# A change to a kernel

A Trainium2 kernel in raw Bass. Each change is traced through the code before it is run; then its result is given, and at the end why.

## The inputs

From the reference program:

~~~python
D_MODEL = 1024
BATCH = 1
SEQ = 256
DEPTH = 2
CHUNK = 64
HEAD_DIM = 64
N_Q_HEADS = 8
N_KV_HEADS = 2
ATTN_WIDTH = N_Q_HEADS * HEAD_DIM
KV_WIDTH = N_KV_HEADS * HEAD_DIM
WINDOW = 128
WINDOW_CHUNKS = WINDOW // CHUNK
ROPE_DIM = HEAD_DIM // 4
ROPE_THETA = 500000.0
CONV_WIDTH = D_MODEL // 2
CONV_KERNEL = 31
SSM_WIDTH = D_MODEL // 2
SSM_GROUP = 16
SSM_GROUPS = SSM_WIDTH // SSM_GROUP
SSM_STATE = 64
N_BRANCH = 3
D_FF = -(-8 * D_MODEL // (3 * 256)) * 256
EPS = 1e-6
DT_MIN = 1e-3
DT_MAX = 1e-1
NEG_INF = -1e30
OFF_K = ATTN_WIDTH
OFF_V = OFF_K + KV_WIDTH
OFF_CA = OFF_V + KV_WIDTH
OFF_CB = OFF_CA + CONV_WIDTH
OFF_SU = OFF_CB + CONV_WIDTH
OFF_G = OFF_SU + SSM_WIDTH
IN_WIDTH = OFF_G + N_BRANCH * D_MODEL
kernel_name = "hybrid_swa_conformer_s5_adaln_trunk"
~~~

The reference program's inputs, by name, type and shape:

~~~text
x: float32 [1, 256, 1024]
c: float32 [1, 1024]
positions: int32 [1, 256]
w_mod: float32 [2, 1024, 6144]
b_mod: float32 [2, 6144]
norm1_g: float32 [2, 1024]
w_in: float32 [2, 1024, 5376]
attn_sinks: float32 [2, 8]
w_attn_o: float32 [2, 512, 1024]
conv_dw_w: float32 [2, 31, 512]
conv_dw_b: float32 [2, 512]
conv_ln_g: float32 [2, 512]
conv_ln_b: float32 [2, 512]
conv_pw_w: float32 [2, 512, 1024]
ssm_a_re: float32 [2, 32, 64]
ssm_a_im: float32 [2, 32, 64]
ssm_log_dt: float32 [2, 32]
ssm_b_re: float32 [2, 32, 64, 16]
ssm_b_im: float32 [2, 32, 64, 16]
ssm_c_re: float32 [2, 32, 16, 64]
ssm_c_im: float32 [2, 32, 16, 64]
ssm_d: float32 [2, 512]
ssm_glu_a: float32 [2, 512, 1024]
ssm_glu_b: float32 [2, 512, 1024]
w_out: float32 [2, 1024, 1024]
norm2_g: float32 [2, 1024]
w_ffn_in: float32 [2, 1024, 5632]
w_ffn_out: float32 [2, 2816, 1024]
final_norm_g: float32 [1024]
~~~

## The kernel

This version passes the check below. Parts that the changes do not touch are left out, as marked.

~~~python
from contextlib import ExitStack
import numpy as np
import concourse.bass as bass
from concourse import mybir
ALU = mybir.AluOpType
ACT = mybir.ActivationFunctionType
F32 = mybir.dt.float32
F32R = mybir.dt.float32r
I32 = mybir.dt.int32
AX_X = mybir.AxisListType.X
P = 128
D = 1024
T = 256
DEPTH = 2
DK = D // P
# ... lines 16 to 25 left out
GROUP = 16
# ... lines 27 to 29 left out
FK = DFF // P
# ... lines 31 to 56 left out
NAMES = block_names()
NB = len(NAMES)
AT = {name: i for i, name in enumerate(NAMES)}
# ... lines 60 to 62 left out
    kind, n = name
    return TILES if kind in SINGLE or kind in PAIRED and n % 2 else 1
UNIT0 = [sum(n_units(NAMES[j]) for j in range(i)) for i in range(NB + 1)]
UNITS = UNIT0[NB]
NF = FK // 2
WIDE = range(AT[("glb", 0)], AT[("wo", 0)])
def plan_banks():
    bank_of, before, owner = {}, {}, {}
# ... lines 71 to 73 left out
        for i, (kind, n) in enumerate(NAMES):
# ... lines 75 to 96 left out
SCORES_AT = {19 + 3 * r: r for r in range(4)}
PROBS_AT = {t + PROBS_LAG: r for t, r in SCORES_AT.items()}
ATTEND_AT = {t + PROBS_LAG + 1: r for t, r in SCORES_AT.items()}
# ... lines 100 to 108 stand in the diff
BEFORE_NORM = (AT[("wo", 3)], NB - 1)
MIX_TURN_AT = {2 * AT[("cp", 1)] + 1: (0, 1), 2 * AT[("wo", 0)]: (2,), 2 * AT[("wo", 0)] + 1: (3,)}
PREP_AT = AT[("fg", 1)]
ACC_AT = {i: (1, ng, NORM_MODS + n) for ng, places in enumerate(((41, 42, 43, 44, 46, 47), (53, 56, 58, 59, 61, 62)))
          for n, i in enumerate(places)}
# ... lines 114 to 120 stand in the diff
C_SPREAD_AT = [{3: 0, 4: 1}, {PREP_AT + 15: 0, PREP_AT + 17: 1}]
TAPS_AT = [11, 2 * (PREP_AT + 19)]
DECAY_AT = [12, 2 * (PREP_AT + 20)]
# ... lines 124 to 148 left out
    for mi in range(1, DEPTH * NB):
# ... lines 150 to 152 left out
    count, slot_of, landed, after = [0] * N_RAW, {}, {}, {}
# ... lines 154 to 177 left out
class Steps:
    def __init__(self, sem):
        self.sem, self.n = sem, 0
    def __call__(self, ins):
        self.n += 1
        ins.then_inc(self.sem, 1)
        return self.n
def trunk(nc, A, out):
    with ExitStack() as ctx:
        def sb(name, shape, dt=F32):
            return ctx.enter_context(nc.sbuf_tensor(name, shape, dt))
        def sem(name):
            return ctx.enter_context(nc.semaphore(name))
        bank = [ctx.enter_context(nc.psum_tensor(f"bank{n}", [P, 512], F32)) for n in range(8)]
        b_mod, b_y = bank[2], bank[3]
        b_z = bank[4:8]
        b_out = bank[4:6]
        b_s, b_t = bank[6], bank[7]
        raw = [sb(f"raw{n}", [P, 2048]) for n in range(N_RAW)]
        whi = [sb(f"whi{n}", [P, 2048], F32R) for n in range(N_HI)]
# ... lines 198 to 205 stand in the diff
        blo = sb("blo", [P, 4, T], F32R)
        blx = sb("blx", [P, 2 * STEPS * CT * P])
# ... lines 208 to 226 left out
        tmp = sb("tmp", [P, 2, T])
# ... lines 228 to 234 left out
        ident = sb("ident", [P, P])
        ones = sb("ones", [P, P])
# ... lines 237 to 254 left out
        bn = yc[:, 0:2, :].rearrange("p a (s i) -> p a s i", i=GROUP)
# ... lines 256 to 280 left out
        s_b = [sem(f"b_landed{l}") for l in range(DEPTH)]
# ... lines 282 to 287 left out
        s_hi, s_unit, s_modused, s_modacc = sem("hi_ready"), sem("unit_ready"), sem("mod_weights_used"), sem("mod_accumulated")
        s_lo = {"pool": sem("lo_ready_pool"), "dve": sem("lo_ready_dve")}
        s_dve, s_act = sem("dve_step"), sem("act_step")
        s_out = sem("out_stored")
        ldt_spread, vec_tr, vec_cp, c_tr, silu_c, c_ready = (
            sem(n) for n in "ldt_spread vec_tr vec_cp c_tr silu_c c_ready".split())
        g_row, row_zero, s_bias, mod_row, mod_tr, mod_ready, scale_ready, g_ready = (
            sem(n) for n in "g_row row_zero bias_landed mod_row mod_tr mod_ready scale_ready g_ready".split())
        sq_ready, rb_ready, rms_ready, diag_ready, xt_ready, rinv_spread, rinv_copied, h_full, hhi_ready, hlo_ready = (
            sem(n) for n in "sq_ready rb_ready rms_ready diag_ready xt_ready rinv_spread rinv_copied h_full hhi_ready hlo_ready".split())
        mixed, mixt_ready, wo_read, fo_read, s_final_g = (
            sem(n) for n in "mixed mixt_ready wo_read fo_read final_g_landed".split())
        u_ready, z_ready, z_used, s_ready, y_ready, y_used, ys_hi, ys_lo = (
            sem(n) for n in "u_ready z_ready z_used s_ready y_ready y_used ys_hi ys_lo".split())
        qk_ready, rot_ready, rope_ready, vt_ready, v_ready = (
            sem(n) for n in "qk_ready rot_ready rope_ready vt_ready v_ready".split())
        sc_ready, mx_ready, ex_ready, den_ready, pr_ready, pt_ready, pt_copied, pv_ready, at_copied, at_hi, at_lo = (
            sem(n) for n in "sc_ready mx_ready ex_ready den_ready pr_ready pt_ready pt_copied pv_ready at_copied at_hi at_lo".split())
        sigb_ready, uc_ready, first_tap, conv_ready, csum_ready, mean_ready, cent_ready, csq_ready, cvar_ready, cstd_ready, cnorm_ready, csilu_ready, c_hi, c_lo = (
# ... lines 307 to 314 stand in the diff
            sem(n) for n in "pos_copied rope_ang rope_sin tab_ang tab_sin tab_ready".split())
        wo_half, fin_pool, fin_ready, scaled_pool, fin_act, fin_dve = (
            sem(n) for n in "wo_half fin_pool fin_ready scaled_pool fin_act fin_dve".split())
        w_in, w_ffn_in = A["w_in"], A["w_ffn_in"]
# ... lines 319 to 322 left out
        def turned_x(n, k):
            b = (1, 3, 4, 5) if n and n % 2 == 0 else (4, 5, 6, 7)
            return bank[b[k // 2]][:, (k % 2) * T:(k % 2 + 1) * T]
        def rinv_bank(n):
# ... lines 327 to 332 stand in the diff
        block = ctx.enter_context(nc.Block())
        def spread_gate(eng, l, ng):
            eng.wait_ge(s_ready, 2 * l + 2)
            eng.wait_ge(ys_lo, l + 1)
            eng.wait_ge(g_row, 16 * (2 * l + ng))
            eng.dma_start(g1 if ng == 1 else g2, gate_row[2 * l + ng - 1].rearrange("(o n) -> o n", o=1).to_broadcast([P, D])).then_inc(g_ready, 16)
        def store_gate(eng, l, ng):
            eng.wait_ge(mod_row, 3 * l + ng + 1)
            r = 64 * (ng - 1)
            eng.dma_start(gate_row[2 * l + ng - 1].rearrange("(q n) -> q n", q=2), modrow[r:r + 64:32, :]).then_inc(g_row, 16)
        def small_vectors(eng, l):
            for r0, n, name in ((R_N1, 8, "norm1_g"), (R_N2, 8, "norm2_g"), (R_DWB, 4, "conv_dw_b"),
                                (R_LNG, 4, "conv_ln_g"), (R_LNB, 4, "conv_ln_b"), (R_D, 4, "ssm_d")):
                eng.dma_start(rows[r0:r0 + n, :], A[name][l].rearrange("(r c) -> r c", c=P)).then_inc(s_rows[l], 16)
            for r0, name in ((R_ARE, "ssm_a_re"), (R_AIM, "ssm_a_im")):
                eng.dma_start(rows[r0:r0 + ST, :], A[name][l].rearrange("(s g) n -> s (g n)", g=2)).then_inc(s_rows[l], 16)
            eng.dma_start(ldt[:, :], A["ssm_log_dt"][l].rearrange("(s g) -> s g", g=2)).then_inc(s_rows[l], 16)
# ... lines 350 to 358 stand in the diff
        def load_x(eng):
            for j in range(2):
                eng.dma_start(x[:, j, :], A["x"][0, j * P:(j + 1) * P, :]).then_inc(s_x, 16)
        def load_bias(eng, l, ng):
            eng.dma_start(modrow[0:P:32, :],
                          A["b_mod"][l, ng * MODC:(ng + 1) * MODC].rearrange("(q n) -> q n", q=4)).then_inc(s_bias, 16)
        def late_constants(eng):
            eng.dma_start(rot[:, :], A["c_rot"]).then_inc(s_const2, 16)
            eng.dma_start(posi, A["positions"].to_broadcast([P, T])).then_inc(s_const2, 16)
            eng.dma_start(sink[:, :, :], A["attn_sinks"].rearrange("(o l) q -> o l q", o=1).to_broadcast([P, DEPTH, NQ])).then_inc(s_const2, 16)
        @block.sync
        def _(sp):
            sp.dma_start(crow[:, :], A["c"].rearrange("b (r c) -> (b r) c", c=P)).then_inc(s_c, 16)
            sp.dma_start(ident[:, :], A["c_ident"]).then_inc(s_const, 16)
            sp.dma_start(consts[:, :], A["c_small"]).then_inc(s_const, 16)
            def main(l, i, dst):
# ... lines 375 to 390 left out
                if kind in ("cp", "gla", "glb"):
                    w = A[{"cp": "conv_pw_w", "gla": "ssm_glu_a", "glb": "ssm_glu_b"}[kind]]
                    return [(k4, by_k(w, l)[:, :, n * 512:(n + 1) * 512])]
                if kind in ("fg", "fu"):
                    c0 = n * BC + (DFF if kind == "fu" else 0)
                    return [(k8, by_k(w_ffn_in, l)[:, :, c0:c0 + BC])]
                return [(dst.rearrange("p (k n) -> p k n", k=2), by_k(A["w_ffn_out"], l)[:, 2 * n:2 * n + 2, :])]
            for item in ITEMS:
                if item == ITEMS[1]:
# ... lines 400 to 406 stand in the diff
                was = AFTER.get(item)
                if was and was[0] == "main":
                    e = lo_engine(was[2])
                    sp.wait_ge(s_lo[e], LO_NO[(was[1], was[2])] + 1)
                elif was in ACC_NO:
                    sp.wait_ge(s_modacc, ACC_NO[was] + 1)
                elif was:
                    sp.wait_ge(s_modused, mod_no(was) + 1)
                dst, landed, _ = landed_in(item)
                if item[0] == "mod":
# ... lines 417 to 421 left out
                    if k == 6 and (l, ng) != (0, 0):
                        sp.wait_ge(mod_tr, 3 * l + ng)
                        load_bias(sp, l, ng)
                    sp.dma_start(dst, A["w_mod"][l, k * P:(k + 1) * P, ng * MODC:(ng + 1) * MODC]).then_inc(landed, 16)
                else:
                    if item[1:] == (0, AT[("gc", 3)]) and DEPTH > 1:
                        sp.wait_ge(gl_read, 4)
                        small_vectors(sp, 1)
                        load_taps(sp, 1)
                    for d, src in main(item[1], item[2], dst):
                        sp.dma_start(d, src).then_inc(landed, 16)
# ... lines 433 to 439 stand in the diff
                        spread_gate(sp, DEPTH - 1, 2)
                    if item[1:] == (DEPTH - 1, AT[("fg", 0)]):
                        sp.wait_ge(s_ready, 2 * DEPTH)
                        sp.dma_start(final_g, A["final_norm_g"].rearrange("(o n) -> o n", o=1).to_broadcast([P, D])).then_inc(s_final_g, 16)
            for j, c, done, value in ((0, 0, scaled_pool, 1), (0, 1, fin_act, 1), (1, 1, fin_dve, 1), (1, 0, fin_act, 2)):
                sp.wait_ge(done, value)
                sp.dma_start(out[0, j * P:(j + 1) * P, c * 512:(c + 1) * 512], gates[:, j, c * 512:(c + 1) * 512]).then_inc(s_out, 16)
            sp.wait_ge(s_out, 64)
        @block.tensor
        def _(pe):
            mm = nc.tensor.matmul
# ... lines 451 to 495 left out
            def keep_busy(o, n):
                for _ in range(n):
                    mm(o[:, 0:P], ident[:, :], ones[:, :], start=True, stop=True, skip_group_check=True)
# ... lines 499 to 513 left out
            def spread_rinv(n, t):
# ... lines 515 to 517 left out
                mm(rinv_bank(n)[:, t * P:(t + 1) * P], ones[:, :], rinv[:, t * P:(t + 1) * P], start=True, stop=True,
                   skip_group_check=True).then_inc(rinv_spread, 1)
# ... lines 520 to 625 left out
            def prep_round(l, n):
                b = n - 2
                if b < 0:
                    pe.wait_ge(c_twice, l + 1)
                else:
                    pe.wait_ge(bc_src, 2 * l + b // STEPS + 1)
                if l and n == 0:
                    pe.wait_ge(tap_cp, l + 1)
                elif l:
                    pe.wait_ge(bc_cp, ROUNDS * l + n)
                elif n >= 2:
                    pe.wait_ge(bc_cp, n - 1)
                elif n:
                    pe.wait_ge(mod_ready, 1)
                else:
                    pe.wait_ge(vec_cp, 1)
                for k in range(CT):
                    if b < 0:
                        src = csrc[:, n, k, :]
                    else:
                        t = b % STEPS
                        src = bsrc[b // STEPS][:, ST * t + 4 * k:ST * t + 4 * k + 4, :].rearrange("p s i -> p (s i)")
                    last = nc.tensor.transpose(round_bank(l, n)[:, k * P:(k + 1) * P], src, ident[:, :])
                last.then_inc(bc_tr, 1)
# ... lines 650 to 674 left out
            def main_block(l, i, middle):
                kind, n = NAMES[i]
                mi = l * NB + i
                W, V = whi[mi % N_HI], wlo[mi % N_LO]
                if mi:
# ... lines 680 to 682 left out
                w8 = [w[:, :].rearrange("p (k n) -> p k n", k=DK) for w in (W, V)]
                w4 = [w[:, :].rearrange("p (k n) -> p k n", k=4) for w in (W, V)]
                if n == 0 and kind in ("su", "fg"):
# ... lines 686 to 697 stand in the diff
                                mm(o[:, c * T:(c + 1) * T], w8[1][:, k, c * P:(c + 1) * P], hhi[:, k, :], start=False, stop=False, skip_group_check=True)
                    for k in range(DK):
                        pe.wait_ge(hlo_ready, h0 + k + 1)
                        for c in range(2):
                            last = mm(o[:, c * T:(c + 1) * T], w8[0][:, k, c * P:(c + 1) * P], hlo[:, k, :], start=False, stop=(k == DK - 1),
                                      skip_group_check=True)
                    last.then_inc(s_unit, 1)
                elif kind in SINGLE:
                    if n == 0 and kind != "gla":
                        pe.wait_ge({"ao": at_lo, "cp": c_lo, "glb": ys_lo}[kind], l + 1)
                    for t in range(TILES):
# ... lines 709 to 712 left out
                        last.then_inc(s_unit, 1)
# ... lines 714 to 737 left out
                elif kind == "fo":
                    pe.wait_ge(act_lo, l * NF + n + 1)
                    if n < NF - 2:
# ... lines 741 to 744 left out
                        last.then_inc(s_unit, 1)
                    elif n == NF - 2:
                        for tile in range(3):
                            ffn_out(mi, n, tile)
                            if tile == 1:
                                middle()
                    else:
                        ffn_out(mi, n, 0).then_inc(ffn_sum, 1)
                        ffn_out(mi, n, 1).then_inc(ffn_sum, 1)
                        middle()
                        ffn_out(mi - 1, n - 1, 3).then_inc(s_unit, 1)
                        ffn_out(mi, n, 2).then_inc(ffn_sum, 1)
                        ffn_out(mi, n, 3).then_inc(s_unit, 1)
                else:
                    o = unit_bank(l, i)
                    for c in range(2):
                        for k in range(DK):
                            st = [w[:, k, c * P:(c + 1) * P] for w in w8]
                            last = hi_lo(o[:, c * T:(c + 1) * T], st[0], st[1], hhi[:, k, :], hlo[:, k, :], k == 0, k == DK - 1)
                        if c == 0:
                            middle()
                    last.then_inc(s_unit, 1)
            def small_columns(l):
                pe.wait_ge(s_rows[l], 16 * N_ROWS)
                pe.wait_ge(ldt_spread, l + 1)
                if l:
                    pe.wait_ge(rinv_copied, 2 * l)
# ... lines 772 to 817 left out
            nc.tensor.transpose(b_mod[:, 0:DK], crow[:, :], ident[0:DK, 0:DK]).then_inc(c_tr, 1)
            for k in range(DK):
# ... lines 820 to 827 left out
                    for t in range(TILES):
                        spread_rinv(0, t)
# ... lines 830 to 836 stand in the diff
                if n == 0:
                    return
# ... lines 839 to 878 left out
        def _(pool):
# ... lines 880 to 890 left out
            for l in range(DEPTH):
                for i in range(NB):
                    if lo_engine(i) != "pool":
                        continue
                    mi = l * NB + i
# ... lines 896 to 909 left out
        def _(act):
            step = Steps(s_act)
            fn = nc.scalar.activation
            def halves(ap):
                return ap.rearrange("p (c t) -> p c t", c=2)
# ... lines 915 to 922 left out
            def unit(l, i, n=0):
                act.wait_ge(s_unit, l * UNITS + UNIT0[i] + n + 1)
                return bank[BANK_OF[(l, i, n)]][:, :]
# ... lines 926 to 949 left out
            def norm_hi(n, k0, k1):
                shift = M_SH2 if n % 2 else M_SH1
                for k in range(k0, k1):
                    act.wait_ge(h_full, DK * n + k + 1)
                    fn(hhi[:, k, :], h[:, k, :], ACT.Identity, bias=modv[:, shift + k:shift + k + 1]).then_inc(hhi_ready, 1)
            def rinv_copy(n):
                act.wait_ge(rinv_spread, TILES * (n + 1))
                fn(rinv_rows[:, :], rinv_bank(n)[:, 0:T], ACT.Copy).then_inc(rinv_copied, 1)
            def mix_hi(l, g):
# ... lines 959 to 967 stand in the diff
                fn(pw[:, 4], pw[:, 1], ACT.Sin, scale=PI_LOW).then_inc(prep_sin, 1)
            def round_copy(l, n):
                act.wait_ge(bc_tr, ROUNDS * l + n + 1)
                src = round_bank(l, n)[:, :]
                if n >= 2:
                    a, t = divmod(n - 2, STEPS)
                    fn(bl[:, a, t], src.rearrange("p (c n) -> p c n", c=CT), ACT.Copy).then_inc(bc_cp, 1)
                else:
                    if n == 0:
                        act.wait_ge(ct_zero, l + 1)
                    for g in range(2):
                        r = slice(HEAD * g, HEAD * (g + 1))
                        c = round_bank(l, n)[r, :].rearrange("p (s g o) -> p s g o", s=ST, g=2)[:, :, g, :]
                        fn(ct[r, n, :, GROUP * g:GROUP * (g + 1)], c, ACT.Copy, scale=(1.0, -1.0)[n])
                        last = fn(cc[r, n, :, :], c, ACT.Copy, scale=(1.0, -1.0)[n])
                    last.then_inc(bc_cp, 1)
# ... lines 984 to 1044 left out
            def att_hi(l):
                act.wait_ge(at_copied, 4 * (l + 1))
                act.wait_ge(s_unit, used(l * NB + AT[("gla", 1)]))
                fn(bhi[:, :, :], att, ACT.Copy).then_inc(at_hi, 1)
# ... lines 1049 to 1059 stand in the diff
                last.then_inc(csilu_ready, 1)
                act.wait_ge(csilu_ready, l + 1)
                act.wait_ge(s_unit, used(l * NB + AT[("ao", 1)]))
                fn(bhi[:, :, :], yc[:, :, :], ACT.Copy).then_inc(c_hi, 1)
# ... lines 1064 to 1067 left out
            def post(l, i):
# ... lines 1069 to 1073 left out
                elif kind == "q":
                    fn(qT[:, two, :], halves(unit(l, i)), ACT.Copy).then_inc(qk_ready, 1)
# ... lines 1076 to 1079 left out
                elif kind == "cb":
                    if 2 * l + n:
                        act.wait_ge(uc_ready, 2 * l + n)
                    fn(tmp[:, :, :], halves(unit(l, i)), ACT.Sigmoid).then_inc(sigb_ready, 1)
                elif kind in ("ga", "gc", "gs"):
# ... lines 1085 to 1087 left out
                    for t in range(TILES):
                        act.wait_ge(s_unit, l * UNITS + UNIT0[i] + t + 1)
# ... lines 1090 to 1094 left out
                        fn(gates[:, t, u * 512:(u + 1) * 512], bank[BANK_OF[(l, i - 1, t)]][:, :], ACT.Sigmoid).then_inc(gate_ready, 1)
                elif kind == "glb":
                    for t in range(TILES):
                        b = unit(l, i, t)
                        if n:
# ... lines 1100 to 1110 stand in the diff
                elif kind == "fu":
                    act.wait_ge(act_ready, l * NF + n + 1)
                    if n >= 2:
                        act.wait_ge(s_unit, used(l * NB + AT[("fo", n - 2)]))
                    a = 2 * (n % 2)
                    fn(bhi[:, a:a + 2, :], gate[:, a:a + 2, :], ACT.Copy).then_inc(act_hi, 1)
            def side(l, t):
                if t - 2 in SCORES_AT:
# ... lines 1119 to 1127 left out
                if t in SCORES_AT:
                    softmax_exp(l, SCORES_AT[t])
                if t == ATT_SPLIT_AT:
# ... lines 1131 to 1137 stand in the diff
                for g in MIX_TURN_AT.get(t, ()):
                    mix_hi(l, g)
                if l == 0 and t in ROUND_AT[0]:
                    for n in ROUND_AT[0][t]:
                        round_copy(0, n)
# ... lines 1143 to 1152 left out
            act.dma_start(iota[:, :], A["c_iota"]).then_inc(s_iota, 16)
            act.wait_ge(row_zero, 1)
            load_bias(act, 0, 0)
            act.wait_ge(c_tr, 1)
            fn(cact[:, :], b_mod[:, 0:DK], ACT.Silu).then_inc(silu_c, 1)
# ... lines 1158 to 1169 stand in the diff
                    if i in BEFORE_NORM:
                        fn(unused[:, :], consts[:, 7:8], ACT.Sqrt)
                    if i < NB - 1:
                        hi(l * NB + i + AHEAD)
                    else:
                        for p in range(4):
# ... lines 1176 to 1189 stand in the diff
                                b_spread(nl, B_SPREAD_AT[nl][i])
                            if i in C_SPREAD_AT[nl]:
                                c_spread(nl, C_SPREAD_AT[nl][i])
                    if NAMES[i] == ("wo", 3):
                        rinv_copy(2 * l + 1)
                        norm_hi(2 * l + 1, 0, DK)
# ... lines 1196 to 1204 left out
        def _(dve):
# ... lines 1206 to 1213 left out
            def halves(ap):
                return ap.rearrange("p (c t) -> p c t", c=2)
            def flat(ap):
                return ap[:, :, :].rearrange("p a b -> p (a b)")
            def lo(mi, half=None):
                if mi >= DEPTH * NB or lo_engine(mi % NB) != "dve":
                    return
                dve.wait_ge(s_hi, mi + 1)
                if mi >= N_LO:
                    dve.wait_ge(s_unit, used(mi - N_LO))
                n = slice(0, 2048) if half is None else slice(1024 * half, 1024 * half + 1024)
                part = V.tensor_tensor(wlo[mi % N_LO][:, n], raw[SLOT[("main", *divmod(mi, NB))]][:, n], whi[mi % N_HI][:, n].bitcast(F32),
                                       ALU.subtract)
                if half != 0:
                    part.then_inc(s_lo["dve"], 1)
            def unit(l, i, n=0):
                dve.wait_ge(s_unit, l * UNITS + UNIT0[i] + n + 1)
                return bank[BANK_OF[(l, i, n)]][:, :]
# ... lines 1232 to 1238 left out
            EARLY = ("ao", "cp", "gla", "wo")
# ... lines 1240 to 1246 left out
            def discretize(l):
                a_re, a_im = ssm_a(l)
                k = STEPS + 1
                dve.wait_ge(prep_exp, l + 1)
                step(tt(dr, dt, a_re, ALU.mult))
                then(tt(th, dt, a_im, ALU.mult))
                then(reduce_angle(ang, th, turn))
                then(V.tensor_scalar(turns, ang, 1.0 / TWO_PI, None, ALU.mult))
                steps = bcast(iota[:, NC:NC + k], ST)
                step(tt(pw[:, 0], steps, over_steps(dr).to_broadcast([P, k, ST]), ALU.mult))
                then(tt(pw[:, 1], steps, over_steps(turns).to_broadcast([P, k, ST]), ALU.mult))
                then(V.tensor_scalar(pw[:, 5], pw[:, 1], ROUND, ROUND, ALU.add, ALU.subtract))
                tt(pw[:, 1], pw[:, 1], pw[:, 5], ALU.subtract).then_inc(prep_ang, 1)
                then(tt(d1, a_re, a_re, ALU.mult))
                then(tt(d2, a_im, a_im, ALU.mult))
                then(tt(d1, d1, d2, ALU.add))
                then(V.reciprocal(d2, d1))
            def b_factor(l):
                a_re, a_im = ssm_a(l)
                dve.wait_ge(prep_sin, l + 1)
                then(tt(pw[:, 4], pw[:, 4], pw[:, 4], ALU.mult))
                then(V.tensor_scalar(pw[:, 4], pw[:, 4], -2.0, 1.0, ALU.mult, ALU.add))
                step(tt(p_re, pw[:, 2], pw[:, 4], ALU.mult))
                then(tt(p_im, pw[:, 2], pw[:, 3], ALU.mult))
                nim = p_im[:, 1, :]
                then(V.tensor_scalar(nre, p_re[:, 1, :], 1.0, None, ALU.subtract))
                step(tt(t1, nre, a_re, ALU.mult))
                then(tt(t2, nim, a_im, ALU.mult))
                then(tt(t1, t1, t2, ALU.add))
                then(tt(fre, t1, d2, ALU.mult))
                step(tt(t1, nim, a_re, ALU.mult))
                then(tt(t2, nre, a_im, ALU.mult))
                then(tt(t1, t1, t2, ALU.subtract))
                then(tt(fim, t1, d2, ALU.mult))
                f = [over_steps(x).to_broadcast([P, STEPS, ST]) for x in (fre, fim)]
                g_re, g_im, g = pw[:, 7, 0:STEPS], pw[:, 8, 0:STEPS], pw[:, 0, 0:STEPS]
                step(tt(g_re, p_re[:, 0:STEPS], f[0], ALU.mult))
                then(tt(g, p_im[:, 0:STEPS], f[1], ALU.mult))
                then(tt(g_re, g_re, g, ALU.subtract))
                step(tt(g_im, p_re[:, 0:STEPS], f[1], ALU.mult))
                then(tt(g, p_im[:, 0:STEPS], f[0], ALU.mult))
                then(tt(g_im, g_im, g, ALU.add))
# ... lines 1289 to 1367 left out
            def root(n, t):
                dve.wait_ge(rms_ready, TILES * n + t + 1)
                last = V.reciprocal(rt[:, t:t + 1], rt[:, t:t + 1])
                if n < 2 * DEPTH:
                    then(last)
                    last = V.tensor_scalar(rinv[:, t * P:(t + 1) * P], ident[:, :], rt[:, t:t + 1], None, ALU.mult)
                last.then_inc(diag_ready, 1)
# ... lines 1375 to 1414 left out
            def softmax_norm(l, r):
                dve.wait_ge(ex_ready, 4 * l + r + 1)
                then(V.tensor_tensor(den[:, :], den[:, :], esink[:, :], ALU.add))
                V.reciprocal(rden[:, :], den[:, :]).then_inc(den_ready, 1)
# ... lines 1419 to 1474 left out
                V.tensor_tensor(yc[:, :, :], yc[:, :, :], rows4(mean[:, :], 4), ALU.subtract).then_inc(cent_ready, 1)
            def conv_norm(l):
# ... lines 1477 to 1482 stand in the diff
                dve.wait_ge(ys_hi, l + 1)
# ... lines 1484 to 1491 stand in the diff
                    V.tensor_tensor(uc[:, 2 * n:2 * n + 2, PAD:PAD + T], halves(b), tmp[:, :, :], ALU.mult).then_inc(uc_ready, 1)
                    dve.wait_ge(uc_ready, 2 * l + n + 1)
                elif kind in ("ao", "cp", "gla"):
                    for t in parts:
                        cols = slice(n * 512, (n + 1) * 512)
                        v = 4 * l + 2 * n + t + 1
                        b = unit(l, i, t)
                        if t == 0 and n == 0:
                            dve.wait_ge(gate_ready, 12 * l + {"gla": 4, "ao": 8, "cp": 12}[kind])
                        if kind == "gla":
                            dve.wait_ge(glsig_ready, v)
                            tt(tmp[:, :, :], halves(b), prod[:, 2 * t:2 * t + 2, :], ALU.mult).then_inc(gl_read, 1)
                            dve.wait_ge(gl_read, v)
                            tt(mix[:, t, cols], flat(tmp), gates[:, t, cols], ALU.mult).then_inc(gl_mixed, 1)
                            dve.wait_ge(gl_mixed, v)
                        elif kind == "ao":
                            tt(flat(tmp), b, gates[:, t, cols], ALU.mult).then_inc(ao_read, 1)
# ... lines 1509 to 1515 left out
                elif kind == "wo":
# ... lines 1517 to 1519 left out
                    for p in [p for p in range(5) if PIECES[1][p][1] // 512 == u and PIECES[1][p][0] in parts]:
# ... lines 1521 to 1524 left out
                        else:
                            dve.wait_ge(s_unit, l * UNITS + UNIT0[i] + t + 1)
                        if p == 0:
                            dve.wait_ge(g_ready, 16 * (2 * l + 1))
                        b = b_y if p == 4 else bank[BANK_OF[(l, i - 1, t)]]
                        tt(flat(tmp)[:, 0:c1 - c0], b[:, 0:c1 - c0], g1[:, c0:c1], ALU.mult).then_inc(wo_read, 1)
                        dve.wait_ge(wo_read, v)
                        tt(x[:, t, c0:c1], x[:, t, c0:c1], flat(tmp)[:, 0:c1 - c0], ALU.add).then_inc(x_mid, 1)
                        dve.wait_ge(x_mid, v)
# ... lines 1534 to 1544 stand in the diff
                    dve.wait_ge(g_ready, 16 * (2 * l + 2))
                    for p, (t, c0, c1) in enumerate(PIECES[0]):
                        v = 4 * l + p + 1
                        if p < 3:
                            dve.wait_ge(ffn_sum, 3 * l + p + 1)
                        else:
                            dve.wait_ge(s_unit, used(l * NB + i))
                        tt(flat(tmp), bank[4 + p][:, :], g2[:, c0:c1], ALU.mult).then_inc(fo_read, 1)
                        dve.wait_ge(fo_read, v)
                        tt(x[:, t, c0:c1], x[:, t, c0:c1], flat(tmp), ALU.add).then_inc(x_next, 1)
# ... lines 1555 to 1565 stand in the diff
                            tt(gates[:, 1, c0:c0 + 512], x[:, 1, c0:c0 + 512], final_g[:, c0:c0 + 512], ALU.mult).then_inc(fin_ready, 1)
                        root(2 * l + 2, 1)
            def spread_ldt(l):
                dve.wait_ge(s_rows[l], 16 * N_ROWS)
                V.tensor_copy(ldtr.rearrange("s (g n) -> s g n", g=2), bcast(ldt[:, :], HEAD)).then_inc(ldt_spread, 1)
            def small_vectors_in(l):
# ... lines 1572 to 1575 left out
                V.tensor_copy(ldv[l][:, :], b_y[:, P:P + ST]).then_inc(vec_cp, 1)
            def taps_in(l):
                dve.wait_ge(tap_tr, l + 1)
                V.tensor_copy(tapv[l][:, :, :], b_y[:, 256:384].rearrange("p (c k) -> p c k", c=CT)[:, :, 0:TAPS]).then_inc(tap_cp, 1)
            def side(l, t):
                if l == 0 and t == TAP_COLUMNS_AT:
                    taps_in(0)
# ... lines 1583 to 1589 stand in the diff
                if t in SCORES_AT:
                    softmax_max(l, SCORES_AT[t])
                if t == SSM_Y_AT[l]:
# ... lines 1593 to 1612 left out
                    decay_table(l + 1)
                if t == UC_PAD_AT:
                    dve.wait_ge(bc_tr, ROUNDS * (l + 1))
# ... lines 1616 to 1623 stand in the diff
            spread_ldt(0)
            small_vectors_in(0)
            dve.wait_ge(s_const, 32)
            for t in range(TILES):
                root(0, t)
            dve.wait_ge(s_iota, 16)
            discretize(0)
# ... lines 1631 to 1637 left out
            for l in range(DEPTH):
                for i in range(NB):
# ... lines 1640 to 1644 left out
                    if NAMES[i][0] in EARLY:
                        post(l, i, (0,))
                    side(l, 2 * i + 1)
                    if (l, i) == (0, 2):
                        dve.wait_ge(s_const2, 16 * 3)
# ... lines 1650 to 1655 stand in the diff
                    if l + 1 < DEPTH:
# ... lines 1657 to 1676 stand in the diff
                        lo(l * NB + i + AHEAD, 0)
                        root(2 * l + 1, 1)
                        lo(l * NB + i + AHEAD, 1)
# ... lines 1680 to 1686 stand in the diff
_INS = ("x", "c", "positions", "w_mod", "b_mod", "norm1_g", "w_in", "attn_sinks", "w_attn_o", "conv_dw_w", "conv_dw_b",
        "conv_ln_g", "conv_ln_b", "conv_pw_w", "ssm_a_re", "ssm_a_im", "ssm_log_dt", "ssm_b_re", "ssm_b_im", "ssm_c_re",
# ... lines 1689 to 1709 left out
def kernel(**inputs):
# ... lines 1711 to 1714 left out
    A = {n: nc.dram_tensor(f"in_{n}", a.shape, mybir.dt.from_np(a.dtype), kind="ExternalInput").ap() for n, a in arrays.items()}
# ... lines 1716 to 1719 left out
~~~

## The check

Each version is built for the chip and then run in the instruction-level simulator with its race detector on. The run must end, and the outputs must be finite and agree with the reference within bounds. A version can fail by a data race, a semaphore race, a deadlock, NaN or inf, wrong values, a read of memory that it has not written, or a refusal by the build. The simulator fills memory that was never written with NaN and refuses most reads of bytes that still belong to an earlier tile.

## Change 1, to the kernel above

~~~diff
--- before.py
+++ after.py
@@ -100,9 +100,9 @@
 ATT_SPLIT_AT = 2 * AT[("ga", 0)] + 1
 TAP_COLUMNS_AT = 10
 UC_PAD_AT = 11
-CONV_PIECES = [(19, 20, 22, 23, 25, 27, 28, 30, 31, 33, 35, 36, 38, 39, 41, 43), (14, 15, 19, 20, 22, 24, 26, 28, 30, 31, 33, 35, 37, 39, 41, 43)]
+CONV_PIECES = [(19, 21, 22, 25, 27, 28, 31, 33, 34, 35, 37, 38, 39, 41, 43, 45), (14, 15, 19, 21, 22, 25, 27, 28, 31, 33, 35, 37, 39, 41, 43, 45)]
 CONV_AT = [{t: divmod(n, 8) for n, t in enumerate(ts)} for ts in CONV_PIECES]
-CONV_MEAN_AT, CONV_VAR_AT = 46, 48
+CONV_MEAN_AT, CONV_VAR_AT, CONV_LO_AT = 48, 50, 52
 NORM_MODS = 2
 MOD_AT = {0: {5 + 3 * (n // 2) + n % 2: (1, n) for n in range(DK)} | {19 + 3 * (n // 2) + n % 2: (2, n) for n in range(DK)}}
 MOD_AT[1] = {i: m for i, m in MOD_AT[0].items() if m[0] == 2}
@@ -114,7 +114,7 @@
 SUM_AT = {49: (1, 0), 64: (1, 1)}
 ROUNDS = 2 * STEPS + 2
 B_AT = [{}, {PREP_AT + 2: (0,), PREP_AT + 4: (1,)}]
-ROUND_AT = [{2: (0, 1), 5: (2, 3), 6: (4, 5), 7: (6, 7), 8: (8, 9)}, {2 * (PREP_AT + 5 + n) + 1: (n,) for n in range(ROUNDS)}]
+ROUND_AT = [{5: (2, 3), 6: (4, 5), 7: (6, 7), 8: (8, 9)}, {2 * (PREP_AT + 5 + n) + 1: (n,) for n in range(ROUNDS)}]
 TABLE_AT = [None, 2 * (PREP_AT + 10)]
 POWERS_AT = [[7, 9], [2 * (PREP_AT + 15), 2 * (PREP_AT + 17)]]
 B_SPREAD_AT = [{0: 0, 2: 1}, {PREP_AT + 3: 0, PREP_AT + 5: 1}]
@@ -198,8 +198,8 @@
         wlo = [sb(f"wlo{n}", [P, 2048], F32R) for n in range(N_LO)]
         x = sb("x", [P, TILES, D])
         h = sb("h", [P, DK, T])
-        hhi = sb("hhi", [P, DK, T], F32R)
-        hlo = sb("hlo", [P, DK, T], F32R)
+        hb = sb("hb", [P, DK, 2 * T], F32R)
+        hhi, hlo = hb[:, :, 0:T], hb[:, :, T:2 * T]
         gate = sb("gate", [P, DK, T])
         gates = gate[:, :, :].rearrange("p a b -> p (a b)").rearrange("p (t n) -> p t n", t=TILES)
         bhi = sb("bhi", [P, 4, T], F32R)
@@ -307,8 +307,8 @@
             sem(n) for n in "sigb_ready uc_ready first_tap conv_ready csum_ready mean_ready cent_ready csq_ready cvar_ready cstd_ready cnorm_ready csilu_ready c_hi c_lo".split())
         gate_ready, ao_read, cp_read, glsig_ready, gl_read, gl_mixed = (
             sem(n) for n in "gate_ready ao_read cp_read glsig_ready gl_read gl_mixed".split())
-        x_mid, x_next, silu_ready, act_ready, act_hi, act_lo, ffn_sum = (
-            sem(n) for n in "x_mid x_next silu_ready act_ready act_hi act_lo ffn_sum".split())
+        x_mid, x_next, silu_ready, act_ready, act_hi, act_lo, ffn_sum, ffn_half, ffn_read = (
+            sem(n) for n in "x_mid x_next silu_ready act_ready act_hi act_lo ffn_sum ffn_half ffn_read".split())
         prep_exp, prep_ang, prep_sin, bc_src, bc_tr, bc_cp, ca_ready, kt_ready, kf_zero, kf_ready = (
             sem(n) for n in "prep_exp prep_ang prep_sin bc_src bc_tr bc_cp ca_ready kt_ready kf_zero kf_ready".split())
         pos_copied, rope_ang, rope_sin, tab_ang, tab_sin, tab_ready = (
@@ -327,6 +327,13 @@
             return bank[1 if n == 0 else 3 if n % 2 else 6]
         def round_bank(l, n):
             return b_y if l else (b_y, b_mod)[n % 2]
+        def side_by_side(l, i):
+            return l == DEPTH - 1 and NAMES[i][0] in ("fg", "fu") and NAMES[i] != ("fg", 0)
+        def pair_banks(i):
+            return (bank[0], bank[1]) if NAMES[i][0] == "fg" else (b_mod, b_y)
+        def pair_no(i):
+            kind, n = NAMES[i]
+            return 2 * n - 1 + (kind == "fu")
         gate_row = nc.dram_tensor("gate_row", (2 * DEPTH, D), F32, kind="Internal").ap()
         def x_final(n, p):
             return (x_mid, 5 * (n // 2) + p + 1) if n % 2 else (x_next, 4 * (n // 2 - 1) + p + 1)
@@ -350,9 +357,8 @@
         def load_taps(eng, l):
             for r in ((slice(0, TAPS - 1), slice(TAPS - 1, TAPS)) if l == 0 else (slice(0, TAPS),)):
                 eng.dma_start(taps[l][r, :], A["conv_dw_w"][l][r, :]).then_inc(s_taps[l], 16)
-        def load_b(eng, l):
-            for c, name in enumerate(("ssm_b_re", "ssm_b_im")):
-                eng.dma_start(bn[:, c], A[name][l].rearrange("g n i -> (g n) i").rearrange("(s p) i -> p s i", p=P)).then_inc(s_b[l], 16)
+        def load_b(eng, l, c):
+            eng.dma_start(bn[:, c], A[("ssm_b_re", "ssm_b_im")[c]][l].rearrange("g n i -> (g n) i").rearrange("(s p) i -> p s i", p=P)).then_inc(s_b[l], 16)
         def load_c(eng, l):
             for c, name in enumerate(("ssm_c_re", "ssm_c_im")):
                 eng.dma_start(csrc[:, c, :, 0:HEAD], A[name][l].rearrange("g o n -> (g o) n").rearrange("(s p) n -> p s n", p=P)).then_inc(s_cc[l], 16)
@@ -400,7 +406,7 @@
                     load_x(sp)
                 if item == ("main", 0, 2):
                     load_c(sp, 0)
-                    load_b(sp, 0)
+                    load_b(sp, 0, 0)
                 if item == ("main", 0, 3):
                     late_constants(sp)
                     load_taps(sp, 0)
@@ -433,7 +439,8 @@
                     if item[1] == 0 and DEPTH > 1 and item[2] == AT[("fg", 0)]:
                         sp.wait_ge(c_lo, 1)
                         load_c(sp, 1)
-                        load_b(sp, 1)
+                        load_b(sp, 1, 0)
+                        load_b(sp, 1, 1)
                     if item[1:] == (DEPTH - 1, AT[("fo", 0)]):
                         store_gate(sp, DEPTH - 1, 2)
                     if item[1:] == (DEPTH - 1, AT[("fo", 1)]):
@@ -686,12 +693,16 @@
                     o = unit_bank(l, i)
                     h0 = H_PER_LAYER * l + H0[kind]
                     for k in range(DK):
+                        if mi == 0 and k:
+                            mm(bank[1][:, 0:64], ident[:, :], ones[:, 0:64], start=True, stop=True, skip_group_check=True)
                         pe.wait_ge(hhi_ready, h0 + k + 1)
                         for c in range(2):
                             for w in (w8 if mi else w8[:1]):
                                 mm(o[:, c * T:(c + 1) * T], w[:, k, c * P:(c + 1) * P], hhi[:, k, :], start=(k == 0 and c == 0 and w is w8[0]), stop=False,
                                    skip_group_check=True)
                     if mi == 0:
+                        for r in range(2):
+                            prep_round(0, r)
                         pe.wait_ge(s_lo[lo_engine(0)], LO_NO[(0, 0)] + 1)
                         for k in range(DK):
                             for c in range(2):
@@ -830,7 +841,7 @@
                 if k in (5, 6, 7):
                     keep_busy(bank[0], 4)
             mod_columns(0)
-            keep_busy(bank[0], 10)
+            keep_busy(bank[0], 17)
             def behind_norm(l, i):
                 n = 2 * l + (NAMES[i][0] == "fg")
                 mods = mods_at(l, i)
@@ -959,9 +970,10 @@
                 n, t = divmod(g, TILES)
                 act.wait_ge(mixt_ready, 4 * l + g + 1)
                 fn(hhi[:, 4 * n:4 * n + 4, t * P:(t + 1) * P], (b_s, b_t)[g % 2][:, :].rearrange("p (k q) -> p k q", k=4), ACT.Copy).then_inc(hhi_ready, 1)
-            def prep(l):
+            def prep_dt(l):
                 act.wait_ge(vec_cp, l + 1)
                 fn(small[:, 0, :], ldv[l][:, :], ACT.Exp).then_inc(prep_exp, 1)
+            def prep_steps(l):
                 act.wait_ge(prep_ang, l + 1)
                 fn(pw[:, 2], pw[:, 0], ACT.Exp)
                 fn(pw[:, 3], pw[:, 1], ACT.Sin, scale=2 * PI_LOW)
@@ -1049,11 +1061,13 @@
             def conv_mean(l):
                 act.wait_ge(csum_ready, l + 1)
                 fn(mean[:, :], b_t[:, 0:T], ACT.Copy, scale=1.0 / CW).then_inc(mean_ready, 1)
+            def conv_square(l):
                 act.wait_ge(cent_ready, l + 1)
                 fn(uc[:, :, 0:T], yc[:, :, :], ACT.Square).then_inc(csq_ready, 1)
-            def conv_silu(l):
+            def conv_std(l):
                 act.wait_ge(cvar_ready, l + 1)
                 fn(mean[:, :], b_t[:, T:2 * T], ACT.Sqrt, bias=consts[:, 7:8], scale=1.0 / CW).then_inc(cstd_ready, 1)
+            def conv_silu(l):
                 act.wait_ge(cnorm_ready, l + 1)
                 for c in range(CT):
                     last = fn(yc[:, c, :], yc[:, c, :], ACT.Silu, scale=vec[l][:, R_LNG + c:R_LNG + c + 1], bias=vec[l][:, R_LNB + c:R_LNB + c + 1])
@@ -1100,11 +1114,15 @@
                             act.wait_ge(gl_read, 4 * l + t + 1)
                         fn(prod[:, 2 * t:2 * t + 2, :], halves(b), ACT.Sigmoid).then_inc(glsig_ready, 1)
                 elif kind == "fg":
-                    b = unit(l, i)
-                    if n >= 2:
-                        act.wait_ge(act_lo, l * NF + n - 1)
                     a = 2 * (n % 2)
-                    fn(gate[:, a:a + 2, :], halves(b), ACT.Silu).then_inc(silu_ready, 1)
+                    if side_by_side(l, i):
+                        act.wait_ge(ffn_read, 2 * pair_no(i) + 2)
+                        b = gate[:, a:a + 2, :]
+                    else:
+                        b = halves(unit(l, i))
+                        if n >= 2:
+                            act.wait_ge(act_lo, l * NF + n - 1)
+                    fn(gate[:, a:a + 2, :], b, ACT.Silu).then_inc(silu_ready, 1)
                 elif kind == "wo":
                     for p in {1: (0, 1), 3: (2, 3, 4)}.get(n, ()):
                         mean_square(2 * l + 1, p)
@@ -1131,7 +1149,11 @@
                     att_hi(l)
                 if t == CONV_MEAN_AT:
                     conv_mean(l)
+                if t == CONV_MEAN_AT + 1:
+                    conv_square(l)
                 if t == CONV_VAR_AT:
+                    conv_std(l)
+                if t == CONV_VAR_AT + 1:
                     conv_silu(l)
                 if t == SSM_HI_AT[l]:
                     ssm_hi(l)
@@ -1158,12 +1180,16 @@
             act.wait_ge(s_const, 32)
             for p in range(4):
                 mean_square(0, p)
-            prep(0)
+            prep_dt(0)
+            prep_steps(0)
             table(0)
             rinv_copy(0)
+            load_b(act, 0, 1)
             hi(0)
             norm_hi(0, 0, DK)
             hi(1)
+            for n in range(2):
+                round_copy(0, n)
             for l in range(DEPTH):
                 for i in range(NB):
                     side(l, 2 * i)
@@ -1176,14 +1202,15 @@
                             mean_square(2 * l + 2, p)
                         hi(l * NB + i + AHEAD)
                     side(l, 2 * i + 1)
-                    if l + 1 < DEPTH:
-                        if i == PREP_AT:
-                            prep(l + 1)
-                    if (l, i) == (0, 2):
+                    if l + 1 < DEPTH and i == PREP_AT:
+                        prep_dt(l + 1)
+                    if (l, i) == (0, 3):
                         act.wait_ge(rope_ang, 1)
                         fn(sinr[:, :], tmp[:, 0, :], ACT.Sin)
                         fn(cosr[:, :], tmp[:, 0, :], ACT.Sin, scale=0.5).then_inc(rope_sin, 1)
                     post(l, i)
+                    if l + 1 < DEPTH and i == PREP_AT + 1:
+                        prep_steps(l + 1)
                     if l == 0:
                         for nl in range(DEPTH):
                             if i in B_SPREAD_AT[nl]:
@@ -1477,6 +1504,7 @@
                 dve.wait_ge(cstd_ready, l + 1)
                 then(V.reciprocal(mean[:, :], mean[:, :]))
                 V.tensor_tensor(yc[:, :, :], yc[:, :, :], rows4(mean[:, :], 4), ALU.mult).then_inc(cnorm_ready, 1)
+            def conv_lo(l):
                 dve.wait_ge(c_hi, l + 1)
                 V.tensor_tensor(blo[:, :, :], yc[:, :, :], bhi[:, :, :].bitcast(F32), ALU.subtract).then_inc(c_lo, 1)
             def ssm_lo(l):
@@ -1484,8 +1512,19 @@
                 in_time = "p k (n j) -> p k n j"
                 tt(blo[:, :, :].rearrange(in_time, j=STEPS), ys[:, :, :].rearrange("p k (j n) -> p k n j", j=STEPS),
                    bhi[:, :, :].bitcast(F32).rearrange(in_time, j=STEPS), ALU.subtract).then_inc(ys_lo, 1)
+            def add_sides(l, i, c):
+                kind, n = NAMES[i]
+                if c == 0:
+                    dve.wait_ge(ffn_half, pair_no(i) + 1)
+                else:
+                    dve.wait_ge(s_unit, l * UNITS + UNIT0[i] + 1)
+                b = pair_banks(i)[c]
+                o = tmp[:, c, :] if kind == "fu" else gate[:, 2 * (n % 2) + c, :]
+                V.tensor_reduce(o, b[:, :].rearrange("p (s t) -> p t s", s=2), AX_X, ALU.add).then_inc(ffn_read, 1)
             def post(l, i, parts=(0, 1)):
                 kind, n = NAMES[i]
+                if side_by_side(l, i):
+                    add_sides(l, i, 1)
                 if kind == "ca":
                     b = unit(l, i)
                     dve.wait_ge(sigb_ready, 2 * l + n + 1)
@@ -1534,11 +1573,15 @@
                         if p == 3:
                             root(2 * l + 1, 0)
                 elif kind == "fu":
-                    b = unit(l, i)
                     a = slice(2 * (n % 2), 2 * (n % 2) + 2)
                     v = l * NF + n + 1
+                    if side_by_side(l, i):
+                        dve.wait_ge(ffn_read, 2 * pair_no(i) + 2)
+                        b = tmp[:, :, :]
+                    else:
+                        b = halves(unit(l, i))
                     dve.wait_ge(silu_ready, v)
-                    V.tensor_tensor(gate[:, a, :], halves(b), gate[:, a, :], ALU.mult).then_inc(act_ready, 1)
+                    V.tensor_tensor(gate[:, a, :], b, gate[:, a, :], ALU.mult).then_inc(act_ready, 1)
                     dve.wait_ge(act_hi, v)
                     V.tensor_tensor(blo[:, a, :], gate[:, a, :], bhi[:, a, :].bitcast(F32), ALU.subtract).then_inc(act_lo, 1)
                 elif kind == "fo" and n == NF - 1:
@@ -1555,11 +1598,12 @@
                         dve.wait_ge(x_next, v)
                         if p == 1 and l + 1 < DEPTH:
                             lo((l + 1) * NB, 0)
-                    root(2 * l + 2, 0)
+                        if p == 2 and l + 1 == DEPTH:
+                            root(2 * l + 2, 0)
                     if l + 1 < DEPTH:
+                        root(2 * l + 2, 0)
                         lo((l + 1) * NB, 1)
                         root(2 * l + 2, 1)
-                        lo((l + 1) * NB + 1, 0)
                     else:
                         dve.wait_ge(s_final_g, 16)
                         for c0 in (0, 512):
@@ -1583,7 +1627,7 @@
                 if t == ROPE_AT:
                     for c in range(3):
                         rope(l, c)
-                if t - 1 in SCORES_AT:
+                if t - 1 in SCORES_AT and t % 2:
                     softmax_norm(l, SCORES_AT[t - 1])
                 if t == ATT_SPLIT_AT:
                     att_lo(l)
@@ -1616,8 +1660,12 @@
                     then(V.memset(uc[:, :, 0:PAD], 0.0))
                 if t in CONV_AT[l]:
                     conv(l, *CONV_AT[l][t])
+                if t in SCORES_AT and t % 2:
+                    softmax_norm(l, SCORES_AT[t])
                 if t == CONV_VAR_AT:
                     conv_norm(l)
+                if t == CONV_LO_AT:
+                    conv_lo(l)
             V.memset(modrow[:, :], 0.0).then_inc(row_zero, 1)
             dve.wait_ge(silu_c, 1)
             V.tensor_copy(cact32[:, :, :], bcast(cact[:, :], 32)).then_inc(c_ready, 1)
@@ -1650,6 +1698,7 @@
                         then(V.tensor_copy(tmp[:, 1, :], posi))
                         then(V.tensor_scalar(tmp[:, 1, :], tmp[:, 1, :], consts[:, 6:7], None, ALU.mult))
                         reduce_angle(tmp[:, 0, :], tmp[:, 1, :], kT[:, :]).then_inc(rope_ang, 1)
+                    if (l, i) == (0, 3):
                         dve.wait_ge(rope_sin, 1)
                         then(V.tensor_tensor(cosr[:, :], cosr[:, :], cosr[:, :], ALU.mult))
                         then(V.tensor_scalar(cosr[:, :], cosr[:, :], -2.0, 1.0, ALU.mult, ALU.add))
@@ -1657,20 +1706,22 @@
                         if i == PREP_AT - 1:
                             small_vectors_in(l + 1)
                             taps_in(l + 1)
-                        if i == PREP_AT:
-                            discretize(l + 1)
-                        if i == PREP_AT + 1:
-                            b_factor(l + 1)
                     if l + 1 < DEPTH and NAMES[i] == ("wo", 2):
                         spread_ldt(l + 1)
+                    if side_by_side(l, i):
+                        add_sides(l, i, 0)
                     if i < NB - 1 and NAMES[i] != ("wo", 3):
                         if i != NB - 2:
                             lo(l * NB + i + AHEAD)
                     if (l, i) == (0, 0):
                         b_source(0, 1)
+                    post(l, i, (1,) if NAMES[i][0] in EARLY else (0, 1))
                     if l + 1 < DEPTH and i in B_AT[l + 1]:
                         b_source(l + 1, B_AT[l + 1][i][0])
-                    post(l, i, (1,) if NAMES[i][0] in EARLY else (0, 1))
+                    if l + 1 < DEPTH and i == PREP_AT:
+                        discretize(l + 1)
+                    if l + 1 < DEPTH and i == PREP_AT + 1:
+                        b_factor(l + 1)
                     for m3 in acc_at(l, i):
                         mod_accumulate(*m3)
                     if NAMES[i] == ("wo", 3):
@@ -1680,7 +1731,7 @@
                         norm(l, "fg", 2 * l + 1, scale2, M_SH2)
                 if l + 1 < DEPTH:
                     norm(l + 1, "su", 2 * l + 2, scale1, M_SH1)
-                    lo((l + 1) * NB + 1, 1)
+                    lo((l + 1) * NB + 1)
             dve.wait_ge(diag_ready, TILES * (2 * DEPTH + 1))
             dve.wait_ge(fin_ready, 2)
             V.tensor_scalar(gates[:, 1, 512:1024], gates[:, 1, 512:1024], rt[:, 1:2], None, ALU.mult).then_inc(fin_dve, 1)
~~~

### Trace

**Step 1. The diff in order.**
- Schedule constants: `CONV_PIECES`, `CONV_MEAN_AT` 46→48, `CONV_VAR_AT` 48→50, new `CONV_LO_AT` 52; `ROUND_AT[0]` loses `2: (0, 1)`.
- `hhi` and `hlo` become halves of one tile `hb` `[P, DK, 2T]`.
- New semaphores `ffn_half` and `ffn_read`.
- New helpers `side_by_side`, `pair_banks` (bank 0/1 for fg, bank 2/3 for fu), `pair_no`.
- `load_b` takes a component; SP loads 0, ACT loads 1 for layer 0; SP loads both for layer 1.
- PE, n == 0 su/fg branch: filler matmul into `bank[1]` when `mi == 0 and k`, then `prep_round(0, 0)` and `(0, 1)`.
- PE: `keep_busy(bank[0], 17)`.
- ACT: `prep` split in two, `conv_mean` and `conv_silu` split, fg reads `gate` when side by side, early `round_copy`, rope sine moved to block 3.
- DVE: `conv_lo` split off, `add_sides` added, fu reads `tmp`, `softmax_norm` placement, `root` and `lo` moves, `discretize`/`b_factor` after `post`.

**Step 2. Conv pieces.** Does each list still hold 16 entries? Layer 0: 19, 21, 22, 25, 27, 28, 31, 33, 34, 35, 37, 38, 39, 41, 43, 45 makes 16. Layer 1: 14, 15, 19, 21, 22, 25, 27, 28, 31, 33, 35, 37, 39, 41, 43, 45 makes 16. `divmod(n, 8)` covers both halves, and 45 precedes the mean at 48. Counts hold.

**Step 3. Conv normalisation.** ACT does the mean at 48, square at 49, std at 50, silu at 51. DVE waits `cstd_ready` at 50 and `c_hi` at 52. The ACT silu waits `cnorm_ready`, which DVE gives at 50. The chain is forward in slot number on both queues. The PE slots for the sums stand in left-out lines.

**Step 4. Softmax norm.** Is each r normalised exactly once? `SCORES_AT` has 19, 22, 25, 28. For 19 and 25 the new test `t in SCORES_AT and t % 2` fires at 19 and 25, while the older one at 20 and 26 is blocked by `t % 2`. For 22 and 28 the older one fires at 23 and 29. Each r runs once, in order 0 to 3. At 19 DVE first runs `softmax_max`, then the norm waits `ex_ready`, which ACT produces in its own side 19. No cycle in these lines.

**Step 5. The tile `hb`.** Size per partition is 8·512·4 = 16384 bytes, the sum of the two former tiles, so no growth. `hhi[:, k, :]` is 256 contiguous elements with row stride 512. `mix_hi` writes `hhi[:, 4*n:4*n+4, ...]`, a three-dimensional pattern that remains legal. Values are unaffected.

**Step 6. Filler matmul in `bank[1]`.** `rinv_bank(0)` is `bank[1]`, and ACT reads it in `rinv_copy(0)`. Can the filler overlap that read? The first filler comes at k = 1, after `pe.wait_ge(hhi_ready, h0 + 1)`. ACT raises that in `norm_hi`, placed after `rinv_copy(0)` in the strict FIFO queue, and `norm_hi` itself waits `h_full` from the norm. The printed queue order closes the overlap with that read; the su bank assignment is in left-out lines.

**Step 7. Early rounds.** `prep_round(0, 0)` waits `c_twice` and `vec_cp`; `prep_round(0, 1)` waits `c_twice` and `mod_ready`. They fill `b_y` and `b_mod`; ACT's `round_copy(0, 0)` and `(0, 1)` wait `bc_tr` 1 and 2. ACT issues `hi(0)`, all of `norm_hi(0)` and `hi(1)` before them, so PE has all eight `hhi_ready` values first. Round 2 still waits `bc_cp` ≥ 1. `c_twice` and `ct_zero` have producers in left-out `pool` lines.

**Step 8. `load_b`.** For layer 0 two increments of 16 still reach `s_b[0]`, now from SP and ACT; for layer 1 both come from SP. The total remains 32. The wait on it is not printed.

**Step 9. `add_sides`, first trip.** In layer 1, `side_by_side(1, i)` is true for every fg and fu but fg 0. DFF is 11·256 = 2816, so FK = 22 and NF = 11. The first such block is fu 0 with `pair_no` = 0−1+1 = 0. DVE runs `add_sides(l, i, 0)`, which starts with `dve.wait_ge(ffn_half, pair_no(i) + 1)`, that is `ffn_half` ≥ 1. Next fg 1 asks for 2, and the last, fu 10, asks for 21.

Who raises `ffn_half`? It is a new name, created in this diff, so an unchanged left-out line cannot name it. In the diff it occurs in the semaphore list and in that wait, nowhere else. Is there an increment under some other path in PE code? The final `else` of `main_block`, which serves fu 0 and fg 1 and later, is printed and unchanged:
`for c in range(2): for k in range(DK): ... hi_lo(o[:, c * T:(c + 1) * T], ...)`, then `if c == 0: middle()`, then `last.then_inc(s_unit, 1)`. It raises `s_unit` only, and writes `unit_bank(l, i)`, not the pair of banks. The PE hunks touch only the n == 0 branch and the filler count. Nothing uses `hb` as a 512-wide moving operand either. So `ffn_half` stays at 0.

**Step 10. Following the stall.** DVE stops at layer 1, fu 0. It never raises `ffn_read`, so ACT's `act.wait_ge(ffn_read, 2 * pair_no(i) + 2)` for fg 1, value 4, is never met. DVE's `act_ready` for fu 0 does not arrive, so ACT at fu 0 waits on `act_ready` before it can reach fg 1 at all. `act_lo` lacks its layer 1 values, so PE stops at fo 0 on `act_lo` ≥ NF + 1 = 12. `fin_dve` and the other final signals never come, and SP waits at the stores. The stall holds on every schedule.

**Step 11. Consumer arithmetic.** `ffn_read` would rise by two per pair block: fu 0 waits 2, fg 1 waits 4, fu 10 waits 42, over 21 blocks. The consumer counts agree; only the producer half is absent. The reduce views a 512-column bank as `t s` with s = 2, a single PSUM input, legal for VectorE.

**Step 12. Other moves.** `lo((l + 1) * NB + 1)` whole raises `s_lo` once, as two halves did. `root(2 * l + 2, 0)` runs once in either branch. `discretize` after `post` at PREP_AT still gives `prep_ang`, and ACT waits for it one block later in `prep_steps`. The rope sine at block 3 pairs with the DVE wait at block 3; the `tmp` angle must survive from block 2, and whether a block there writes `tmp` depends on the unprinted order, with `cb` the only early candidate.

**Step 13. Weighing.** The certain fault is `ffn_half`: waited for from 1 to 21 and incremented by no instruction. The possible earlier troubles, `tmp` across block 2 and the bank of su 0, rest on unseen lines and show no fault in print. The forecast is that layer 0 completes and layer 1 hangs at fu 0, with DVE, ACT, PE and SP all waiting.

Verdict before the run: it deadlocks (chance of passing: 2 in 100).

### Result

The version deadlocked.

~~~text
DeadlockException: Deadlock detected!
simulate(): machine quiescent with 9 timeline(s) still parked — deadlock:
  Core 0: DVE is stuck at I-9981 (TensorReduce, kernel.py:1523): ffn_half (Sem214) is 0 and must be >= 1. Nothing found on this core adds to it.
  Core 0: SP is stuck at I-434 (DMACopy, kernel.py:438): lo_ready_dve (Sem130) is 102 and must be >= 103. DVE I-9984 (TensorTensor, kernel.py:1252) would add 1, but comes 2 instructions after I-9981, where DVE is stuck; 29 more instructions would add to it.
  Core 0: PL is stuck at I-7015 (TensorTensor, kernel.py:916): x_next (Sem208) is 4 and must be >= 5. DVE I-10213 (TensorTensor, kernel.py:1597) would add 1, but comes 137 instructions after I-9981, where DVE is stuck; 3 more instructions would add to it.
  Core 0: PE is stuck at I-5764 (EventSemaphore, just before kernel.py:459): lo_ready_dve (Sem130) is 102 and must be >= 103. DVE I-9984 (TensorTensor, kernel.py:1252) would add 1, but comes 2 instructions after I-9981, where DVE is stuck; 29 more instructions would add to it.
  Core 0: ACT is stuck at I-8023 (Activation, kernel.py:1134): act_ready (Sem210) is 11 and must be >= 12. DVE I-9989 (TensorTensor, kernel.py:1584) would add 1, but comes 5 instructions after I-9981, where DVE is stuck; 10 more instructions would add to it.
~~~

## Trying a fix

Step 9 of the trace found this fault: `DVE is stuck at I-9981`, the `TensorReduce` of `add_sides`, because `ffn_half (Sem214) is 0 and must be >= 1` and nothing adds to it. The PE must fill `pair_banks(i)`, signal each half, and wait before reusing a bank.

~~~diff
--- before.py
+++ after.py
@@ -767,4 +767,20 @@
                         ffn_out(mi, n, 2).then_inc(ffn_sum, 1)
                         ffn_out(mi, n, 3).then_inc(s_unit, 1)
+                elif side_by_side(l, i):
+                    p = pair_no(i)
+                    if p == 0:
+                        pe.wait_ge(silu_ready, l * NF + 1)
+                    for c in range(2):
+                        o = pair_banks(i)[c]
+                        if p >= 2:
+                            pe.wait_ge(ffn_read, 2 * (p - 2) + c + 1)
+                        for k in range(DK):
+                            mm(o[:, :], w8[0][:, k, c * P:(c + 1) * P], hb[:, k, :], start=(k == 0), stop=False, skip_group_check=True)
+                            last = mm(o[:, 0:T], w8[1][:, k, c * P:(c + 1) * P], hhi[:, k, :], start=False, stop=(k == DK - 1),
+                                      skip_group_check=True)
+                        if c == 0:
+                            last.then_inc(ffn_half, 1)
+                            middle()
+                    last.then_inc(s_unit, 1)
                 else:
                     o = unit_bank(l, i)
~~~

Each of the 21 blocks now raises `ffn_half` once and `s_unit` once, and the two 256-column sides sum to the same three products as before. A bank is rewritten only after the `ffn_read` of two pair blocks earlier, and fu 0 waits for the silu of fg 0. The risk is an unprinted user of banks 0 to 3 in the layer 1 feed-forward, or a later fault that the stall hid. Success is likelier than not. Chance of passing: 77 in 100.

The patched version passed the check.

The run confirms that the stall is gone and that the outputs agree with the reference within bounds; the patched version was not run on a chip. The patch cures the fault: it supplies the `[P, 512]` products and `ffn_half`. The wait on `silu_ready` allows for the bank of `fg` 0, which stands in left-out lines; no run tested that wait alone, so its need is not proven. The first use of each of banks 0 to 3 by the new branch also rests on left-out lines, which assign the other users of those banks, and the pass settles it for the simulator only. It gives up overlap of `fu` 0 with that silu.

## Why change 1 failed

A wait for at least 1 on a semaphore that starts at 0 needs an instruction that increments it, and the reduce behind the wait needs the instruction that writes its banks. The code gives this rule, and the message agrees. Before the change ACT and DVE reached these blocks through `unit(l, i)`, whose wait on `s_unit` the final `else` branch of the PE serves. Dropping the new wait alone would leave the reduce without the products it sums (not run).

On a chip. It would hang too, since the debugging page of the Trainium skill names unsatisfiable semaphore waits as a usual cause of hangs (not run).

The trace in hindsight. The forecast of a deadlock was right, and step 9 decided it.

Step 10 is false in two places. "PE stops at fo 0 on `act_lo` ≥ NF + 1 = 12": PE stops earlier, on `lo_ready_dve` 103, because `lo` follows `add_sides` on the stopped queue. "SP waits at the stores": SP is stuck at I-434, with the same wait for 103 before a weight load.

The recounts hold: waits of 1 to 21 on `ffn_half`, and 2, 4 and 42 on `ffn_read`. The message confirms ACT at `act_ready` 12. Steps 3, 6, 7, 8 and 12 rested partly on left-out lines. The patched version leaves those places unchanged and passes, which settles them for the simulator only.

To carry over. When a change adds a wait on a semaphore, find the increments that can meet it and the instruction that writes the data read behind it. Then follow the stopped queue in program order to see what the other engines miss first.
